# A change to a kernel

A Trainium2 kernel in raw Bass. Each change is traced through the code before it is run; then its result is given, and at the end why.

## The inputs

From the reference program:

~~~python
D_MODEL = 1024
BATCH = 1
SEQ = 256
DEPTH = 2
CTX_LEN = 256
GRID_W = 64
N_MIXERS = 4
Q_BLOCK = 128
ROPE_THETA = 10000.0
NORM_EPS = 1e-6
N_MOD = 9
D_FF = 2816
NEG_INF = -1e30
DA_QK_DIM = 64
DA_HEADS = D_MODEL // (2 * DA_QK_DIM)
DA_V_DIM = 2 * DA_QK_DIM
DA_QKV = 2 * DA_HEADS * 2 * DA_QK_DIM + DA_HEADS * DA_V_DIM
GA_HEAD_DIM = 128
GA_HEADS = D_MODEL // GA_HEAD_DIM
GA_KV_HEADS = 2
MLA_HEADS = 16
MLA_Q_RANK = 256
MLA_KV_RANK = 128
MLA_NOPE_DIM = 64
MLA_ROPE_DIM = 32
MLA_V_DIM = 64
SWA_HEAD_DIM = 64
SWA_HEADS = D_MODEL // SWA_HEAD_DIM
SWA_KV_HEADS = 2
WINDOW = 128
BAND = Q_BLOCK + 2 * WINDOW
DEPTH_2 = 1
HEAD_DIM = 64
DSA_GROUPS = ((128, 1), (512, 4), (2048, 16))
DSA_HEADS_PER_GROUP = 4
DSA_HEADS = DSA_HEADS_PER_GROUP * len(DSA_GROUPS)
MOBA_HEADS = 8
MOBA_BLOCK = 256
MOBA_TOPK = 3
MOBA_Q_CHUNK = 64
D_FF_2 = ((8 * D_MODEL // 3 + 127) // 128) * 128
DSA_WIDTH = DSA_HEADS * HEAD_DIM
MOBA_WIDTH = MOBA_HEADS * HEAD_DIM
EPS = 1e-6
NEG = -1e30
def setup_inputs(seed=0):
    out = dict(first_inputs(seed))
    for name, value in second_inputs(seed + 1).items():
        if name != "x":
            out[name + "_2"] = value
    return out
def setup_inputs(seed=0):
    import zlib
    import numpy as np
    out = dict(_drawn_inputs(seed))
    spreads = {}
    factors = {'da_subln': 4.321,
     'ga_q_norm': 8.0,
     'ga_k_norm': 8.0,
     'norm_ffn1_2': 8.0,
     'norm_mix_2': 8.0,
     'norm_ffn2_2': 23.447,
     'norm_final_2': 8.123}
    for name, (base, spread) in spreads.items():
        noise = np.random.default_rng([zlib.crc32(name.encode()), seed]).standard_normal(out[name].shape)
        drawn = base * np.exp(spread * noise) if base else spread * noise
        out[name] = __import__('jax').numpy.asarray(drawn.astype(out[name].dtype))
    for name, factor in factors.items():
        out[name] = (out[name] * factor).astype(out[name].dtype)
    return out
~~~

## The kernel

This version passes the check below. Parts that the changes do not touch are left out, as marked.

~~~python
import numpy as np
import concourse.bass as bass
import concourse.mybir as mybir
D = 1024
CH = D // 128
CTX, SEQ = 256, 256
TOK = CTX + SEQ
FULL, LAT = slice(0, TOK), slice(CTX, TOK)
DFF = 2816
FCH = DFF // 128
EPS = 1e-6
MASKED = -1e30
GRID_W = 64
# ... lines 14 to 19 stand in the diff
DSA_GROUPS = ((128, 1), (512, 4), (2048, 16))
DSA_HPG = 4
MOBA_HEADS, HEAD64 = 8, 64
LAMBDA_INIT = 0.2
MODS = 9 * CH
# ... lines 25 to 28 left out
COL = {}
# ... lines 30 to 32 left out
    COL[_name] = _at
    _at += _n
NCOL = _at
# ... lines 36 to 41 left out
def sub_blocks():
    spec = [("ffn", FULL, FULL, 0, 0), ("da", FULL, FULL, 0, 1), ("ffn", FULL, FULL, 0, 2),
            ("ffn", FULL, FULL, 1, 0), ("ga", FULL, LAT, 1, 1), ("ffn", LAT, LAT, 1, 2),
            ("ffn", LAT, LAT, None, 0), ("b2", LAT, LAT, None, 1), ("ffn", LAT, LAT, None, 2)]
    ada, at = {}, ADA_FIRST
    for n, body in ((0, (FCH - ADA_FREE) // 2), (2, (FCH - ADA_FREE) // 2), (3, None)):
        out_tiles = sum(ADA_OUT) if body is not None else 0
        body = body if body is not None else (2 * MODS - at) // 4
        ada[n] = (at, body, out_tiles)
# ... lines 51 to 62 stand in the diff
        sums += len(halves(tok_out))
# ... lines 64 to 69 stand in the diff
        out.append(b)
    cols = [TW] * t
    for b in out:
        if b["kind"] == "ffn":
            cols[b["t_out"]:b["t_out"] + 3 * CH] = [128 * (k1 - k0) for k0, k1 in out_parts("ffn")] * CH
# ... lines 75 to 91 left out
def mixer_plan(kind, t0):
# ... lines 93 to 138 left out
    order, turns, ropes, norms, clock, pending = [], 0, 0, 0, 0, []
    heads = done = 0
    def add(op, x):
# ... lines 142 to 158 left out
        u["blocks"] = [(g, kt) for g in range(len(u["set"]["v"])) for kt in range(u["tiles"])]
# ... lines 160 to 168 left out
        it, _, k1 = part
# ... lines 170 to 173 left out
        op, it, _ = pending.pop(n)
# ... lines 175 to 178 left out
        for n, (_, _, due) in enumerate(pending):
# ... lines 180 to 188 left out
    def parts(s):
# ... lines 190 to 203 left out
    for part in lead:
# ... lines 205 to 211 left out
        last = sets[-1]["s"]
# ... lines 213 to 239 left out
        for part in mine[:third]:
# ... lines 241 to 247 left out
        for part in mine[third:2 * third]:
# ... lines 249 to 265 left out
        for part in mine[2 * third:]:
# ... lines 267 to 274 left out
def build(nc, A):
    F32, F32R = mybir.dt.float32, mybir.dt.float32r
    ACT, ALU, AX = mybir.ActivationFunctionType, mybir.AluOpType, mybir.AxisListType
    BLOCKS, COLS = sub_blocks()
# ... lines 279 to 294 left out
    take, _ = region(H0)
    h = take("h", [CH, TOK])
    take, _ = region(U0)
    u_hi, u_lo = take("u_hi", [CH, TOK], F32R), take("u_lo", [CH, TOK], F32R)
    take, _ = region(U0)
    y = take("y", [CH, TOK])
    take, _ = region(U0)
    final = take("final", [CH, SEQ])
    take, _ = region(GU0)
    gu_hi, gu_lo = take("gu_hi", [FCH, TOK], F32R), take("gu_lo", [FCH, TOK], F32R)
    take, _ = region(GU0 + 4 * TOK * 4)
    first_a = take("first_a", [7, D])
    take, _ = region(GU0 + FCH * TOK * 4)
    first_b = take("first_b", [9, D])
    take, _ = region(U0)
    sq_first = take("sq_first", [CH, TOK])
    take, _ = region(U0 + CH * TOK * 4)
    lam_t = take("lam_t", [2, DA_QK])
    take, _ = region(GU0 + (FCH - ADA_FREE) * TOK * 4)
    ada_hi = take("ada_hi", [2, D])
    take, _ = region(GU0 + (2 * FCH - ADA_FREE) * TOK * 4)
    ada_lo = take("ada_lo", [2, D])
    take, _ = region(U0 + CH * TOK * 4)
    ada_out = take("ada_out", [ADA_SLOTS, D])
    take, _ = region(GU0)
# ... lines 320 to 339 left out
    take, _ = region(MIX0 - (2 * SEQ + 2 * 768 + 2 * 768 + 2048) * 4)
    sig_a, sig_b, mg = take("sig_a", [2, SEQ]), take("sig_b", [2, SEQ]), take("mg", [2, SEQ])
    take, _ = region(RING0)
    w_raw, w_hi = take("w_raw", [RING, TW]), take("w_hi", [RING, TW], F32R)
    take, _ = region(RING0)
# ... lines 345 to 347 left out
    col = take("col", [NCOL])
    mcol = take("mcol", [2, 2 * MODS])
    a_col, g_col = take("a_col", [12, CH]), take("g_col", [12, CH])
    ones = take("ones", [128])
    rstd = take("rstd", [TOK])
    sqsum = rstd
    sq = take("sq", [2, TOK])
    s_up = sq
    ada_sum = take("ada_sum", [2, 2])
    silu_c, silu_t = take("silu_c", [2, D]), take("silu_t", [CH, 2])
    stat = take("stat", [4, 8])
    small = take("small", [16])
    assert at[0] <= nc.sbuf_usable_end, at[0] - nc.sbuf_usable_end
    psum = nc.alloc_psum_tensor("psum", [128, 8, 512], F32)
    PVB, SUMS, RSTD = 2, 6, 7
# ... lines 363 to 368 left out
    sem = nc.alloc_semaphore
    raw_landed = [sem(f"raw_landed{i}") for i in range(RING)]
    ada_landed = [sem(f"ada_landed{i}") for i in range(ADA_SLOTS)]
    hi_ready, lo_ready, tile_used = sem("hi_ready"), sem("lo_ready"), sem("tile_used")
    cond_in, tables_in, consts_in, dist_in = sem("cond_in"), sem("tables_in"), sem("consts_in"), sem("dist_in")
    h_in = [sem("h_low_in"), sem("h_high_in")]
    set_up = sem("set_up")
    silu_c_ready, ada_dot, m_done, coefs = sem("silu_c_ready"), sem("ada_dot"), sem("m_done"), sem("coefs")
    silu_t_ready, scale_step = sem("silu_t_ready"), sem("scale_step")
    scale_in, shift_in = [sem(f"scale_in{c}") for c in range(CH)], [sem(f"shift_in{c}") for c in range(CH)]
    first_sq, first_sum, first_rstd = sem("first_sq"), sem("first_sum"), sem("first_rstd")
    shift_sum, shift_ready = sem("shift_sum"), sem("shift_ready")
    lam_sum, lam_exp, lam_ready, lam_step = sem("lam_sum"), sem("lam_exp"), sem("lam_ready"), sem("lam_step")
# ... lines 382 to 387 stand in the diff
    y_evac, ysq_ready, yacc_ready, yss_ready = sem("y_evac"), sem("ysq_ready"), sem("yacc_ready"), sem("yss_ready")
    sqsum_zero, ymul_ready = sem("sqsum_zero"), sem("ymul_ready")
    out_ready, out_done = sem("out_ready"), sem("out_done")
    MS = {}
    for kind in ("da", "ga", "b2"):
        MS[kind] = {name: sem(f"{kind}_{name}") for name in (
# ... lines 394 to 396 left out
    sig_ready, gate_part, gate_sum, mhi_ready, merged_ready = (sem("sig_ready"), sem("gate_part"), sem("gate_sum"),
                                                               sem("mhi_ready"), sem("merged_ready"))
    PAIR0, ADA0 = 2, 2
    def conds(b):
        if b["layer"] is None:
            return [(b["tok"], None)]
        both = [(slice(0, CTX), 2 * b["layer"] + 1), (LAT, 2 * b["layer"])]
        return [x for x in both if b["tok"] in (FULL, x[0])]
# ... lines 405 to 410 left out
    def first_tile(n):
        return first_a[:, n, :] if n < 7 else first_b[:, n - 7, :]
    def u_count(b, p, c):
        return 2 * c + p + 1 if b["n"] == 0 else CH * (b["up"] + p) + c + 1
    def other(tok):
# ... lines 416 to 424 stand in the diff
    def sq_of(c, tok):
# ... lines 426 to 431 stand in the diff
        j, tok, _ = b["pieces"][i]
        if b["split"] and tok == LAT:
            splits = [x for x in BLOCKS if x["split"] and x["n"] < b["n"]]
            return lat_done, sum(len(tail_of(x, LAT)) for x in splits) + tail_of(b, LAT).index(i) + 1
        parts = len(out_parts(b["kind"]))
# ... lines 437 to 442 left out
    def pair_bank(m):
        return PAIR_BANKS[m % 3]
# ... lines 445 to 469 left out
    def pv_bank(kind, s, tok=LAT):
# ... lines 471 to 487 left out
    def _(sp):
# ... lines 489 to 496 left out
        def load(src, t):
            if t >= RING:
                sp.wait_ge(tile_used, t - RING + 1)
            sp.dma_start(w_raw[:, t % RING, 0:COLS[t]], src).then_inc(raw_landed[t % RING], 16)
# ... lines 501 to 505 left out
        sp.dma_start(col[:, :], A["columns"]).then_inc(consts_in, 16)
# ... lines 507 to 512 left out
        for b in BLOCKS:
            t0 = b["t_body"]
            if b["kind"] == "ffn":
# ... lines 516 to 519 left out
                if body_steps and t0:
                    sp.wait_ge(tile_used, t0)
# ... lines 522 to 527 left out
                for j in range(CH):
# ... lines 529 to 531 left out
                    if out_tiles and j < len(ADA_OUT):
                        sp.wait_ge(tile_used, b["t_out"])
                        sp.wait_ge(m_done, first)
                        for x in range(sum(ADA_OUT[:j]), sum(ADA_OUT[:j + 1])):
                            load_ada("output", first + x, x % ADA_SLOTS)
            elif b["kind"] == "b2":
                load_whole(A["b2_qkv"], t0, 0, RING)
                sp.wait_ge(tile_used, t0)
# ... lines 540 to 549 left out
        for half in range(2):
            sp.wait_ge(out_ready, 4 * half + 4)
            c = slice(4 * half, 4 * half + 4)
            sp.dma_start(A["out"][:, c, :], final[:, c, :]).then_inc(out_done, 16)
        sp.wait_ge(out_done, 32)
    @block.gpsimd
    def _(pool):
# ... lines 557 to 563 stand in the diff
            last.then_inc(lo_ready, 1)
        def rests(t, end):
            for n in range(t, end):
                rest(n)
        rests(0, N_TILES)
    @block.scalar
    def _(act):
        logs = [0]
        scalar = nc.scalar
        def head(t):
            slot, cols = t % RING, COLS[t]
            act.wait_ge(raw_landed[slot], 16 * (t // RING + 1))
            scalar.activation(w_hi[:, slot, 0:cols], w_raw[:, slot, 0:cols], ACT.Copy).then_inc(hi_ready, 1)
        def tile_done(t):
            act.wait_ge(tile_used, t + 1)
        made = [0]
        def heads_to(t):
            while made[0] <= min(t, N_TILES - 1):
                head(made[0])
                made[0] += 1
        def refill(t):
            heads_to(t + AHEAD)
        def rstd_of(out, ss, scale, ready, freed=None, log=None):
# ... lines 587 to 595 left out
            scalar.activation(out, log, ACT.Exp, scale=-0.5).then_inc(ready, 1)
        act.wait_ge(cond_in, 16)
        scalar.preload_act_table_set(SILU_SET)
        scalar.activation(silu_t[:, :, :], silu_t[:, :, :], ACT.Silu).then_inc(silu_t_ready, 1)
# ... lines 600 to 608 left out
        def rstd_h(nb, p, tok):
            act.wait_ge(hss_ready, nb["np"] + p + 1)
            total, kept = psum[:, RSTD, tok], rstd[:, tok]
            out, log = (kept, total) if nb.get("raw") else (total, kept)
            rstd_of(out, psum[:, SUMS, tok], 1.0 / D, rstd_h_ready, log=log)
        def rstd_y(b, p, tok):
            act.wait_ge(yss_ready, b["gp"] + p + 1)
            rstd_of(psum[:, SUMS, tok], psum[:, SUMS, tok], 1.0 / D, rstd_y_ready, log=rstd[:, tok])
# ... lines 617 to 623 stand in the diff
                scalar.activation(u_hi[:, c, tok], v1[:, c % 4, tok], ACT.Copy).then_inc(uhi_ready, 1)
            else:
                (_, m), = conds({**nb, "tok": tok})
                scalar.activation(u_hi[:, c, tok], v1[:, c % 4, tok], ACT.Identity, bias=shift_of(nb, m, c))\
                      .then_inc(uhi_ready, 1)
        def first_norm(b):
            heads_to(0)
            act.wait_ge(consts_in, 32)
            scalar.activation(silu_c[:, :, :], silu_c[:, :, :], ACT.Silu).then_inc(silu_c_ready, 1)
# ... lines 633 to 639 left out
            for c in range(CH):
                act.wait_ge(shift_sum, c + 1)
                bias = COL["ada_b"] + c
                scalar.activation(mcol[:, :, c:c + 1], psum[:, SUMS + c % 2, 0:2].rearrange("p (c o) -> p c o", o=1),
                                  ACT.Identity, bias=col[:, bias:bias + 1]).then_inc(shift_ready, 1)
                act.wait_ge(shift_ready, c + 1)
                for p, tok in enumerate(halves(FULL)):
                    u_high(b, p, tok, c)
                heads_to(min(c + 2, 5))
# ... lines 649 to 656 stand in the diff
            def at(point):
                i = late_piece(b, point)
                if i is not None:
                    piece_square(b, i)
                if b["split"] and point in HEADS_AT:
# ... lines 662 to 682 left out
        def ffn_body(b):
            tok, f, t0 = b["tok"], b["f"], b["t_body"]
            scalar.preload_act_table_set(SILU_SET)
            for m in range(FCH):
                gate, up, j = t0 + 2 * m, t0 + 2 * m + 1, m % 2
# ... lines 688 to 700 stand in the diff
            t_end = b["t_out"] + b["out_tiles"]
            if b["split"]:
                mine = [i for i in range(len(pieces)) if i not in tail_of(b, halves(FULL)[1])]
                for i in mine:
                    j, tok, _ = pieces[i]
# ... lines 706 to 710 left out
                    for p in range(len(parts)):
                        t = b["t_out"] + len(parts) * j + p
                        tile_done(t)
                        if p == len(parts) - 1:
                            piece_square(b, i)
# ... lines 716 to 721 stand in the diff
                    tile_done(t)
                    if b["layer"] is not None and p == len(parts) - 1:
                        piece_square(b, i)
                    refill(t)
                if b["layer"] is None:
# ... lines 727 to 729 left out
        def mixer(b):
# ... lines 731 to 733 left out
            scale = {"da": DA_QK ** -0.5, "ga": GA_DIM ** -0.5, "b2": 1.0}[kind]
            normed, last_oss = 0, None
            ss_turn = {}
            def evacuate(x):
# ... lines 738 to 740 left out
                if x["norm"]:
                    if x["sq"] >= 2:
                        act.wait_ge(S["turn_ready"], ss_turn[x["sq"] - 2] + 1)
                    ss_turn[x["sq"]] = x["turn"]
                    scalar.activation(dst, src, ACT.Copy)
                    scalar.activation(n_sq[:, x["sq"] % 2, x["tok"]], src, ACT.Square).then_inc(S["proj_evac"], 1)
                else:
                    s = HEAD64 ** -0.5 if kind == "b2" and x["what"] == "q" else 1.0
                    scalar.activation(dst, src, ACT.Copy, scale=s).then_inc(S["proj_evac"], 1)
                refill(x["t"])
            for op, x, turn in order:
# ... lines 752 to 757 left out
                elif op == "ss":
                    act.wait_ge(S["turn_ready"], turn + 1)
                    if normed:
                        act.wait_ge(S["normed"], normed)
                    normed += 1
                    rstd_of(rs[:, x["tok"]], psum[:, TURN[turn % 2], x["tok"]], 1.0 / GA_DIM, S["rs_ready"], turn_freed(S, turn))
                elif op == "S":
# ... lines 765 to 769 left out
                    for m in range(2 if kind == "da" else 1):
# ... lines 771 to 774 left out
                        scalar.activation(prob[:, U % 2, m * 512:m * 512 + n], src, ACT.Exp,
                                          bias=stat[:, U % 4, 2 + m:3 + m], scale=scale,
                                          accum_out=stat[:, U % 4, 4 + m:5 + m]).then_inc(S["exp_done"], 1)
                elif op == "T":
                    u, a, e = x
                    act.wait_ge(S["turn_ready"], turn + 1)
                    scalar.activation(probT[:, u["U"] % 2, a * 128:e * 128], psum[:, TURN[turn % 2], 0:(e - a) * 128],
                                      ACT.Copy).then_inc(turn_freed(S, turn)[0], 1)
# ... lines 783 to 806 left out
        def gates(b):
            scalar.preload_act_table_set(SIG_SET)
            t0 = b["t_body"] + 30
# ... lines 810 to 828 left out
    def _(dve):
        vec = nc.vector
# ... lines 831 to 833 left out
        vec.memset(ones[:, :], 1.0).then_inc(set_up, 1)
        vec.memset(eps, EPS).then_inc(set_up, 1)
        for c in range(1, CH):
# ... lines 837 to 840 left out
            vec.tensor_tensor(sq_first[:, c, :] if c == CH - 1 else total, sq_first[:, 0, :] if c == 1 else total,
                              sq_first[:, c, :], ALU.add).then_inc(first_sum, 1)
        dve.wait_ge(consts_in, 32)
        for m in range(2):
            l0 = COL["lambda"] + 2 * m * DA_QK
            vec.tensor_tensor_reduce(out=lam_t[:, m, :], in0=col[:, l0:l0 + DA_QK], in1=col[:, l0 + DA_QK:l0 + 2 * DA_QK],
                                     scale=1.0, scalar=0.0, op0=ALU.mult, op1=ALU.add,
# ... lines 848 to 856 left out
        def ada(tile, n, junk):
            dve.wait_ge(m_done, n - 1)
# ... lines 859 to 864 left out
            bias = COL["ada_b"] + n
            vec.tensor_scalar(mcol[:, :, n:n + 1], ada_sum[:, n % 2, :].rearrange("p (c o) -> p c o", o=1),
                              col[:, bias:bias + 1], None, ALU.add).then_inc(m_done, 1)
# ... lines 868 to 870 left out
        def ada_finish(n0, n1):
            dve.wait_ge(m_done, n1)
            for layer in range(2):
                for part in range(3):
                    scale, gate = (MODS * layer + (3 * part + w) * CH for w in (1, 2))
                    pre = COL["norm_g"] + (6 * layer + 2 * part) * CH
                    post = pre + CH
                    for c in range(2):
                        n = 3 * (2 * layer + c) + part
                        if n0 < scale + CH <= n1:
                            vec.scalar_tensor_tensor(out=a_col[:, n, :], in0=mcol[:, c, scale:scale + CH], scalar=1.0,
                                                     in1=col[:, pre:pre + CH], op0=ALU.add, op1=ALU.mult).then_inc(coefs, 1)
                            n_coefs[0] += 1
                        if n0 < gate + CH <= n1:
                            vec.scalar_tensor_tensor(out=g_col[:, n, :], in0=mcol[:, c, gate:gate + CH],
                                                     scalar=1.0 if part == 1 else 0.5, in1=col[:, post:post + CH],
                                                     op0=ALU.mult, op1=ALU.mult).then_inc(coefs, 1)
# ... lines 888 to 897 stand in the diff
            done = (CH - 1) * (nb["np"] + p) + c - 1
            dve.wait_ge(hsq_ready, CH * (nb["np"] + p) + c + 1)
            if c > 1:
                dve.wait_ge(hacc_ready, done)
            total = psum[:, RSTD, tok]
            out = sq_of(c, tok) if c == CH - 1 else total
            vec.tensor_tensor(out, sq_of(0, tok) if c == 1 else total, sq_of(c, tok), ALU.add).then_inc(hacc_ready, 1)
        def v_part(nb, p, tok, c, r=None):
            (_, m), = conds({**nb, "tok": tok})
            vec.scalar_tensor_tensor(out=v1[:, c % 4, tok], in0=h[:, c, tok], scalar=norm_gain(nb, m, c),
                                     in1=psum[:, RSTD, tok] if r is None else r[:, tok],
                                     op0=ALU.mult, op1=ALU.mult).then_inc(v1_ready, 1)
        def u_low(nb, p, tok, c):
# ... lines 911 to 917 stand in the diff
            else:
                last = vec.scalar_tensor_tensor(out=u_lo[:, c, tok], in0=v1[:, c % 4, tok], scalar=shift_of(nb, m, c),
                                                in1=u_hi[:, c, tok].bitcast(F32), op0=ALU.add, op1=ALU.subtract)
            last.then_inc(ulo_ready, 1)
        def residual_mul(b, p, tok, c):
            if c >= 2:
                dve.wait_ge(h_ready, CH * (b["rp"] + p) + c - 1)
            vec.tensor_tensor(psum[:, SUMS + c % 2, other(tok)], y[:, c, tok], psum[:, SUMS, tok], ALU.mult)\
               .then_inc(ymul_ready, 1)
        def residual_add(b, p, tok, c):
            dve.wait_ge(ymul_ready, CH * (b["gp"] + p) + c + 1)
            vec.tensor_tensor(h[:, c, tok], psum[:, SUMS + c % 2, other(tok)], h[:, c, tok], ALU.add).then_inc(h_ready, 1)
# ... lines 930 to 939 stand in the diff
            last.then_inc(y_evac, 1)
        def transition(b, nb):
            def at(point):
                i = late_piece(b, point)
                if i is not None:
                    piece(b, i)
            for p, tok in enumerate(halves(b["tok_out"])):
                here = at if p == 0 else lambda point: None
                if b["layer"] is not None:
                    dve.wait_ge(rstd_y_ready, b["gp"] + p + 1)
                    dve.wait_ge(y_evac, b["pc"] + tail_of(b, tok)[-1] + 1)
# ... lines 951 to 976 left out
        def first_norm(b):
            one_more, g = stat[:, 0, :], COL["norm_g"]
            bias = COL["ada_b"] + CH
            vec.tensor_scalar(one_more, col[:, bias:bias + CH], 1.0, None, ALU.add).then_inc(scale_step, 1)
# ... lines 981 to 999 left out
            dve.sem_inc(m_done, ADA_FIRST)
            dve.wait_ge(lam_exp, 1)
            vec.tensor_tensor(small[:, 6:7], small[:, 5:6], small[:, 4:5], ALU.subtract).then_inc(lam_step, 1)
            dve.wait_ge(lam_step, 1)
            vec.tensor_scalar(neg_lam, small[:, 6:7], -LAMBDA_INIT, None, ALU.add).then_inc(lam_ready, 1)
        def ffn_body(b):
            tok, f = b["tok"], b["f"]
            n0, first, _ = b["ada"]
            for m in range(FCH):
                j = m % 2
                if m < 2 * first:
                    for x in range(2):
                        slot = (2 * m + x) % ADA_SLOTS
                        ada_tile_in(n0 + 2 * m + x, slot)
                        ada(ada_tile("body", slot), n0 + 2 * m + x, SUMS)
                if m == 2 * first - 1:
                    ada_finish(n0, n0 + 4 * first)
                if b["raw"]:
                    if m == 0:
# ... lines 1019 to 1034 stand in the diff
                vec.tensor_tensor(gu_lo[:, m, tok], s_up[:, j, tok], gu_hi[:, m, tok].bitcast(F32), ALU.subtract)\
                   .then_inc(gu_ready, 1)
        def output(b):
            n, tok = b["n"], b["tok_out"]
            if b["layer"] is None:
                nb = BLOCKS[n + 1] if n + 1 < len(BLOCKS) else END
                weight = 1.0 if b["part"] == 1 else 0.5
                for i, (j, _, bank) in enumerate(b["pieces"]):
                    dve.wait_ge(*piece_end(b, i))
                    vec.scalar_tensor_tensor(out=h[:, j, tok], in0=psum[:, bank, tok], scalar=weight,
                                             in1=h[:, j, tok], op0=ALU.mult, op1=ALU.add).then_inc(h_ready, 1)
                    if j:
                        hacc(nb, 0, LAT, j - 1)
                        if nb.get("raw"):
                            u_low(nb, 0, LAT, j - 1)
# ... lines 1050 to 1055 stand in the diff
            for i, (j, part, _) in enumerate(b["pieces"]):
                if b["split"] and i in tail_of(b, halves(FULL)[1]):
                    continue
                if b["ada"][2] and j < len(ADA_OUT) and part == FULL:
                    for x in range(sum(ADA_OUT[:j]), sum(ADA_OUT[:j + 1])):
# ... lines 1061 to 1065 left out
        def mixer(b):
# ... lines 1067 to 1069 left out
            scale = {"da": DA_QK ** -0.5, "ga": GA_DIM ** -0.5, "b2": 1.0}[kind]
# ... lines 1071 to 1074 left out
            def combine(u):
# ... lines 1076 to 1079 left out
                vec.reciprocal(stat[:, U % 4, 6:6 + maps], stat[:, U % 4, 4:4 + maps]).then_inc(S["recip"], 1)
# ... lines 1081 to 1084 left out
                if kind != "da":
                    vec.tensor_scalar(out, prob[:, U % 2, 0:n], stat[:, U % 4, 6:7], None, ALU.mult).then_inc(S["pc_ready"], 1)
# ... lines 1087 to 1091 left out
                vec.scalar_tensor_tensor(out=out, in0=prob[:, U % 2, 512:512 + n], scalar=stat[:, U % 4, 7:8],
                                         in1=prob[:, U % 2, 0:n], op0=ALU.mult, op1=ALU.add).then_inc(S["pc_ready"], 1)
# ... lines 1094 to 1098 left out
            for op, x, turn in order:
                if op == "ss":
# ... lines 1101 to 1103 left out
                    vec.scalar_tensor_tensor(out=item_stage(x), in0=item_stage(x), scalar=gain, in1=rs[:, x["tok"]],
                                             op0=ALU.mult, op1=ALU.mult).then_inc(S["normed"], 1)
                elif op == "rot":
                    if x["norm"]:
                        dve.wait_ge(S["normed"], x["norm_n"])
# ... lines 1109 to 1112 left out
                    vec.tensor_tensor(rope_b[:, :], psum[:, TURN[turn % 2], 0:SEQ], sin, ALU.mult).then_inc(turn_freed(S, turn)[0], 1)
                    dve.wait_ge(*turn_freed(S, turn))
                    vec.tensor_tensor(latents(x), rope_a[:, :], rope_b[:, :], ALU.add).then_inc(S["qk_ready"], 1)
# ... lines 1116 to 1168 left out
                elif op == "oss":
# ... lines 1170 to 1172 left out
                    vec.tensor_tensor(o_raw[:, tok], o_raw[:, tok], rs[:, tok], ALU.mult).then_inc(S["on_ready"], 1)
# ... lines 1174 to 1176 left out
        def gates(b):
            t0 = b["t_body"] + 30
            for j in range(CH):
                bank = 4 * (j % 2)
                dve.wait_ge(sig_ready, 2 * j + 2)
                dve.wait_ge(tile_used, t0 + 3 * j + 3)
# ... lines 1183 to 1186 left out
                vec.tensor_tensor(mg[:, j % 2, :], sig_a[:, j % 2, :], sig_b[:, j % 2, :], ALU.add).then_inc(gate_sum, 1)
# ... lines 1188 to 1202 left out
        for c in range(CH):
            g = COL["norm2"] + 3 * CH + c
            vec.scalar_tensor_tensor(out=final[:, c, :], in0=h[:, c, LAT], scalar=col[:, g:g + 1], in1=psum[:, RSTD, LAT],
                                     op0=ALU.mult, op1=ALU.mult).then_inc(out_ready, 1)
    @block.tensor
    def _(pe):
        mm = nc.tensor.matmul
        pe.wait_ge(set_up, 2)
        def blocks(slot, out, moving, ks, first=0, start=True, stop=True, ready=None, rest_ready=None):
            for n, k in enumerate(ks):
                if ready is not None:
                    ready(k)
                w = slice((first + n) * 128, (first + n + 1) * 128)
                x_hi, x_lo = moving(k)
                mm(out, w_hi[:, slot, w], x_hi, start=start and n == 0, stop=False)
                mm(out, w_lo[:, slot, w], x_hi, start=False, stop=False)
                if rest_ready is not None:
                    rest_ready(k)
                last = mm(out, w_hi[:, slot, w], x_lo, start=False, stop=stop and n == len(ks) - 1)
            return last
        def split(t):
            pe.wait_ge(lo_ready, t + 1)
# ... lines 1225 to 1234 stand in the diff
            tok = tok or halves(FULL)[p]
            pe.wait_ge(hacc_ready, (CH - 1) * (nb["np"] + p + 1))
            mm(psum[:, SUMS, tok], ones[:, :], sq_of(CH - 1, tok), start=True, stop=True).then_inc(hss_ready, 1)
        def normed(tok):
            return lambda k: (u_hi[:, k, tok], u_lo[:, k, tok])
        def keep_clock(bank, count=8):
            for _ in range(count):
                mm(psum[:, bank, 0:128], ones[:, :], ones[:, :], start=True, stop=True)
        def u_chunk(b, p):
            return {"ready": lambda k: pe.wait_ge(uhi_ready, u_count(b, p, k)),
                    "rest_ready": lambda k: pe.wait_ge(ulo_ready, u_count(b, p, k))}
        def first_phase(b, tiles, extra=()):
            before = BLOCKS[b["n"] - 1] if b["n"] else None
            split = before is not None and before["split"]
            parts = halves(b["tok"])
            waited = set()
            def run(p, t, bank, ks):
# ... lines 1252 to 1258 stand in the diff
                if p == len(parts) - 1:
                    full = [i for i, (_, _, tok) in enumerate(tiles) if tok == b["tok"]]
                    return len(tiles) - n if n == full[-1] else 1
                return 0
            def done(last, count):
                if count:
                    last.then_inc(tile_used, count)
            if before is not None and before["layer"] is None and b["raw"]:
                for a, e in ((0, 2), (2, 4)):
                    for k in range(CH):
                        for t, bank, _ in tiles[a:e]:
                            last = run(0, t, bank, [k])
                            if k == CH - 1:
                                last.then_inc(tile_used, 1)
                return
            for a, e in ((0, 2), (2, 4)):
                if a and split:
                    pe.wait_ge(y_evac, before["pc"] + len(before["pieces"]) - 2)
# ... lines 1277 to 1290 left out
            for n, (t, bank, _) in enumerate(extra):
                if split and n == 0:
                    pe.wait_ge(y_evac, before["pc"] + len(before["pieces"]))
# ... lines 1294 to 1300 left out
            full = [(n, t, bank) for n, (t, bank, tok) in enumerate(tiles) if tok == b["tok"]]
# ... lines 1302 to 1306 left out
            for t, bank, _ in extra:
                run(1, t, bank, range(CH)).then_inc(tile_used, 1)
        def start_phase(b, tiles):
            pe.wait_ge(silu_t_ready, 1)
            pe.wait_ge(first_sum, CH - 1)
            mm(psum[:, SUMS, :], ones[:, :], sq_first[:, CH - 1, :], start=True, stop=True).then_inc(first_sum, 1)
# ... lines 1313 to 1322 left out
            def run(t, bank, tok, k):
# ... lines 1324 to 1327 left out
                if k == CH - 1:
                    last.then_inc(tile_used, 1)
# ... lines 1330 to 1342 left out
        def ffn_body(b):
            tok, t0 = b["tok"], b["t_body"]
            tiles = [(t0 + n, pair_bank(n // 2) + n % 2, tok) for n in range(6)]
            if b["n"] == 0:
                start_phase(b, tiles[:4])
# ... lines 1348 to 1360 stand in the diff
            parts = out_parts(b["kind"])
            if b["kind"] == "ffn":
                ready = lambda k: pe.wait_ge(gu_ready, FCH * b["f"] + k + 1 + PAIR0)
                moving = lambda tok: lambda k: (gu_hi[:, k, tok], gu_lo[:, k, tok])
            elif b["kind"] == "b2":
# ... lines 1366 to 1375 left out
            for i, (j, tok, bank) in enumerate(b["pieces"]):
                early = b["kind"] in ("da", "ga") and j < 2
                prev = bank_before(b, i)
                if prev is not None:
                    if b["layer"] is None:
                        pe.wait_ge(h_ready, CH * b["rp"] + prev + 1)
                    else:
                        pe.wait_ge(y_evac, b["pc"] + prev + 1)
                for p, (k0, k1) in enumerate(parts):
# ... lines 1385 to 1403 left out
                    if not (b["split"] and tok == LAT):
                        last.then_inc(tile_used, 1)
                    elif ends:
                        last.then_inc(lat_done, 1)
        def mixer(b):
# ... lines 1409 to 1424 left out
            for op, x, turn in order:
# ... lines 1426 to 1495 left out
                elif op == "PV":
# ... lines 1497 to 1510 left out
                    for n, (g, kt) in enumerate(x["blocks"]):
                        half = FULL if kind != "da" else LAT if x["qt"] >= 2 else slice(0, CTX)
# ... lines 1513 to 1541 left out
        def gates(b):
            t0 = b["t_body"] + 30
# ... lines 1544 to 1580 left out
def _tables():
# ... lines 1582 to 1602 left out
    parts = []
# ... lines 1604 to 1612 left out
def kernel(**inputs):
    import concourse.bacc as bacc
    from concourse.bass_utils import run_bass_kernel_spmd
    I = {k: np.asarray(v) for k, v in inputs.items()}
    tables, dist, slopes = _tables()
    col = np.concatenate([
# ... lines 1619 to 1656 left out
~~~

## The check

Each version is built for the chip and then run in the instruction-level simulator with its race detector on. The run must end, and the outputs must be finite and agree with the reference within bounds. A version can fail by a data race, a semaphore race, a deadlock, NaN or inf, wrong values, a read of memory that it has not written, or a refusal by the build. The simulator fills memory that was never written with NaN and refuses most reads of bytes that still belong to an earlier tile.

## Change 1, to the kernel above

~~~diff
--- before.py
+++ after.py
@@ -14,6 +14,7 @@
 THETA = 10000.0
 RING = 6
 AHEAD = 4
+SHIFT_COLS = 2
 TW = 1024
 DA_HEADS, DA_QK = 8, 64
 GA_HEADS, GA_KV, GA_DIM = 8, 2, 128
@@ -51,12 +52,12 @@
         at += 4 * body + out_tiles
     assert at == 2 * MODS
     body_tiles = {"ffn": 2 * FCH, "da": 3 * DA_HEADS, "ga": 2 * GA_KV + GA_HEADS, "b2": 30 + 3 * CH}
-    out, t, f, norms, sums, gated, pieces = [], 0, 0, 0, 0, 0, 0
+    out, t, f, norms, sums, gated, pieces, added = [], 0, 0, 0, 0, 0, 0, 0
     for n, (kind, tok_in, tok_out, layer, part) in enumerate(spec):
         b = {"n": n, "kind": kind, "tok": tok_in, "tok_out": tok_out, "layer": layer, "part": part,
              "t_body": t, "t_out": t + body_tiles[kind], "f": f, "ada": ada.get(n, (0, 0, 0)),
-             "np": norms - 2, "up": norms, "rp": sums, "gp": gated, "pc": pieces, "split": tok_out == FULL,
-             "raw": layer is None and kind == "ffn",
+             "np": norms - 2, "up": norms, "rp": sums, "gp": gated, "pc": pieces, "ac": added, "split": tok_out == FULL,
+             "raw": kind == "ffn" and tok_in == LAT, "shifted": kind == "ffn" and tok_in == LAT and layer is not None,
              "vp": sum(len(halves(x["tok"])) for x in out if not x["raw"]), "rn": sum(x["raw"] for x in out),
              "pieces": out_pieces(kind, tok_out)}
         norms += len(halves(tok_in))
@@ -64,6 +65,7 @@
         if layer is not None:
             gated += len(halves(tok_out))
             pieces += len(b["pieces"])
+            added += len(b["pieces"]) - (not b["split"])
         b["out_tiles"] = 3 * CH if kind == "ffn" else CH
         t = b["t_out"] + b["out_tiles"]
         f += kind == "ffn"
@@ -382,6 +384,7 @@
     h_ready, hsq_ready, hacc_ready, hss_ready = sem("h_ready"), sem("hsq_ready"), sem("hacc_ready"), sem("hss_ready")
     lat_done = sem("lat_done")
     ln_done, rstd_h_ready, rstd_y_ready = sem("ln_done"), sem("rstd_h_ready"), sem("rstd_y_ready")
+    shift_hi, shift_lo, bias_in = sem("shift_hi"), sem("shift_lo"), sem("bias_in")
     v1_ready, uhi_ready, ulo_ready = sem("v1_ready"), sem("uhi_ready"), sem("ulo_ready")
     gate_scaled, up_scaled = sem("gate_scaled"), sem("up_scaled")
     silu_ready, g_ready, ghi_ready, gu_ready = sem("silu_ready"), sem("g_ready"), sem("ghi_ready"), sem("gu_ready")
@@ -416,9 +419,20 @@
         return slice(0, CTX) if tok == LAT else LAT
     def v_count(b, p, c):
         return 2 * c + p + 1 if b["n"] == 0 else CH * (b["vp"] + p) + c + 1
-    def plain_gain(b, c):
-        g = COL["norm2"] + b["part"] * CH + c
-        return col[:, g:g + 1]
+    def norm_gain(b, m, c):
+        if m is None:
+            g = COL["norm2"] + b["part"] * CH + c
+            return col[:, g:g + 1]
+        return a_col[:, 3 * m + b["part"], c:c + 1]
+    def raw_gain(b, c):
+        (_, m), = conds({**b, "tok": LAT})
+        return norm_gain(b, m, c)
+    def columns_of(b, tok):
+        return slice(tok.start - SHIFT_COLS, tok.stop) if b["shifted"] else tok
+    def shifts_of(b):
+        n = MODS * b["layer"] + 3 * b["part"] * CH
+        (_, m), = conds(b)
+        return mcol[:, m % 2, n:n + CH].rearrange("p (c o) -> p c o", o=1)
     def shift_of(b, m, c):
         n = MODS * b["layer"] + 3 * b["part"] * CH + c
         return mcol[:, m % 2, n:n + 1]
@@ -426,6 +440,8 @@
         return sq[:, c % 2, tok]
     def tail_of(b, half):
         return [i for i, (_, tok, _) in enumerate(b["pieces"]) if tok == half]
+    def summed(b, i):
+        return b["ac"] + min(i + 1, len(b["pieces"]) - (not b["split"]))
     def bank_before(b, i):
         return max((k for k in range(i) if b["pieces"][k][2] == b["pieces"][i][2]), default=None)
     def piece_end(b, i):
@@ -557,7 +573,7 @@
         def rest(t):
             slot, cols = t % RING, COLS[t]
             pool.wait_ge(hi_ready, t + 1)
-            step = TW // 4 if any(0 <= t - b["t_body"] < RING for b in BLOCKS) else cols
+            step = TW // 4 if any(0 <= t - b["t_body"] < RING + b["raw"] for b in BLOCKS) else cols
             for a in range(0, cols, step):
                 w = slice(a, a + step)
                 last = pool.tensor_tensor(w_lo[:, slot, w], w_raw[:, slot, w], w_hi[:, slot, w].bitcast(F32), ALU.subtract)
@@ -617,7 +633,7 @@
         def u_high(nb, p, tok, c):
             if nb["raw"]:
                 act.wait_ge(h_ready, CH * (nb["np"] + p) + c + 1)
-                scalar.activation(u_hi[:, c, tok], h[:, c, tok], ACT.Identity, scale=plain_gain(nb, c)).then_inc(uhi_ready, 1)
+                scalar.activation(u_hi[:, c, tok], h[:, c, tok], ACT.Identity, scale=raw_gain(nb, c)).then_inc(uhi_ready, 1)
                 return
             act.wait_ge(v1_ready, v_count(nb, p, c))
             if nb["layer"] is None:
@@ -649,8 +665,8 @@
         def piece_square(b, i):
             _, tok, bank = b["pieces"][i]
             act.wait_ge(*piece_end(b, i))
-            if b["pc"] + i >= 2:
-                act.wait_ge(yacc_ready, b["pc"] + i - 1)
+            if b["ac"] + i >= 2:
+                act.wait_ge(yacc_ready, summed(b, i - 2))
             scalar.activation(sq[:, i % 2, tok], psum[:, bank, tok], ACT.Square).then_inc(ysq_ready, 1)
         def transition(b, nb):
             t0 = nb["t_body"] if nb["n"] < len(BLOCKS) else N_TILES
@@ -688,13 +704,20 @@
                 tile_done(gate)
                 if b["raw"]:
                     act.wait_ge(gate_scaled, FCH * b["rn"] + m + 1)
-                    scalar.activation(s_up[:, j, tok], s_up[:, j, tok], ACT.Silu).then_inc(silu_ready, 1)
+                    if b["shifted"]:
+                        act.wait_ge(bias_in, 2 * m + 1)
+                    if b["shifted"]:
+                        scalar.activation(s_up[:, j, tok], s_up[:, j, tok], ACT.Silu, bias=stat[:, m % 4, 0:1]).then_inc(silu_ready, 1)
+                    else:
+                        scalar.activation(s_up[:, j, tok], s_up[:, j, tok], ACT.Silu).then_inc(silu_ready, 1)
                 else:
                     act.wait_ge(gu_ready, FCH * f + m + 1)
                     scalar.activation(s_up[:, j, tok], psum[:, pair_bank(m), tok], ACT.Silu).then_inc(silu_ready, 1)
                 refill(gate)
                 tile_done(up)
                 refill(up)
+                if b["raw"] and m == 0:
+                    heads_to(t0 + 7)
             scalar.preload_act_table_set(EXP_SET)
         def output(b):
             parts, pieces = out_parts(b["kind"]), b["pieces"]
@@ -716,6 +739,10 @@
                         heads_to(min(t + AHEAD, t_end - 1))
                 return
             nb = BLOCKS[b["n"] + 1] if b["n"] + 1 < len(BLOCKS) else END
+            if nb.get("shifted"):
+                act.wait_ge(m_done, 2 * MODS)
+                for x in range(CTX - SHIFT_COLS, CTX):
+                    scalar.activation(u_hi[:, :, x:x + 1], shifts_of(nb), ACT.Copy).then_inc(shift_hi, 1)
             for i, (j, tok, _) in enumerate(pieces):
                 for p in range(len(parts)):
                     t = b["t_out"] + len(parts) * j + p
@@ -888,10 +915,6 @@
                             n_coefs[0] += 1
             if n_coefs[0]:
                 dve.wait_ge(coefs, n_coefs[0])
-        def norm_gain(b, m, c):
-            if m is None:
-                return plain_gain(b, c)
-            return a_col[:, 3 * m + b["part"], c:c + 1]
         def hacc(nb, p, tok, c):
             if c == 0:
                 return
@@ -911,7 +934,7 @@
             (_, m), = conds({**nb, "tok": tok})
             dve.wait_ge(uhi_ready, u_count(nb, p, c))
             if nb["raw"]:
-                last = vec.scalar_tensor_tensor(out=u_lo[:, c, tok], in0=h[:, c, tok], scalar=plain_gain(nb, c),
+                last = vec.scalar_tensor_tensor(out=u_lo[:, c, tok], in0=h[:, c, tok], scalar=raw_gain(nb, c),
                                                 in1=u_hi[:, c, tok].bitcast(F32), op0=ALU.mult, op1=ALU.subtract)
             elif nb["layer"] is None:
                 last = vec.tensor_tensor(u_lo[:, c, tok], v1[:, c % 4, tok], u_hi[:, c, tok].bitcast(F32), ALU.subtract)
@@ -930,10 +953,11 @@
         def piece(b, i):
             j, tok, bank = b["pieces"][i]
             dve.wait_ge(*piece_end(b, i))
-            dve.wait_ge(ysq_ready, b["pc"] + i + 1)
-            if b["pc"] + i:
-                dve.wait_ge(yacc_ready, b["pc"] + i)
-            vec.tensor_tensor(sqsum[:, tok], sqsum[:, tok], sq[:, i % 2, tok], ALU.add).then_inc(yacc_ready, 1)
+            if b["split"] or i + 1 < len(b["pieces"]):
+                dve.wait_ge(ysq_ready, b["pc"] + i + 1)
+                if b["ac"] + i:
+                    dve.wait_ge(yacc_ready, b["ac"] + i)
+                vec.tensor_tensor(sqsum[:, tok], sqsum[:, tok], sq[:, i % 2, tok], ALU.add).then_inc(yacc_ready, 1)
             for part, m in conds({**b, "tok": tok}):
                 gate = g_col[:, 3 * m + b["part"], j:j + 1]
                 last = vec.tensor_scalar(y[:, j, part], psum[:, bank, part], gate, None, ALU.mult)
@@ -1019,16 +1043,25 @@
                         dve.wait_ge(rstd_h_ready, b["np"] + 1)
                     dve.wait_ge(tile_used, b["t_body"] + 2 * m + 1)
                     dve.wait_ge(gu_ready, FCH * f + m - 2 + 1 + PAIR0)
+                    if b["shifted"]:
+                        vec.tensor_copy(stat[:, m % 4, 0:1], psum[:, pair_bank(m), CTX - 1:CTX]).then_inc(bias_in, 1)
                     vec.tensor_tensor(s_up[:, j, tok], psum[:, pair_bank(m), tok], rstd[:, tok], ALU.mult)\
                        .then_inc(gate_scaled, 1)
                     dve.wait_ge(tile_used, b["t_body"] + 2 * m + 2)
                     up = psum[:, pair_bank(m) + 1, tok]
+                    if b["shifted"]:
+                        vec.tensor_copy(stat[:, m % 4, 1:2], psum[:, pair_bank(m) + 1, CTX - 1:CTX]).then_inc(bias_in, 1)
                     vec.tensor_tensor(up, up, rstd[:, tok], ALU.mult).then_inc(up_scaled, 1)
                     dve.wait_ge(up_scaled, FCH * b["rn"] + m + 1)
                 dve.wait_ge(silu_ready, FCH * f + m + 1)
                 dve.wait_ge(tile_used, b["t_body"] + 2 * m + 2)
-                vec.tensor_tensor(s_up[:, j, tok], s_up[:, j, tok], psum[:, pair_bank(m) + 1, tok], ALU.mult)\
-                   .then_inc(g_ready, 1)
+                if b["shifted"]:
+                    dve.wait_ge(bias_in, 2 * m + 2)
+                    vec.scalar_tensor_tensor(out=s_up[:, j, tok], in0=psum[:, pair_bank(m) + 1, tok], scalar=stat[:, m % 4, 1:2],
+                                             in1=s_up[:, j, tok], op0=ALU.add, op1=ALU.mult).then_inc(g_ready, 1)
+                else:
+                    vec.tensor_tensor(s_up[:, j, tok], s_up[:, j, tok], psum[:, pair_bank(m) + 1, tok], ALU.mult)\
+                       .then_inc(g_ready, 1)
                 dve.wait_ge(g_ready, FCH * f + m + 1 + PAIR0)
                 vec.tensor_copy(gu_hi[:, m, tok], s_up[:, j, tok]).then_inc(ghi_ready, 1)
                 dve.wait_ge(ghi_ready, FCH * f + m + 1)
@@ -1050,6 +1083,11 @@
                 if nb.get("raw"):
                     u_low(nb, 0, LAT, CH - 1)
                 return
+            if n + 1 < len(BLOCKS) and BLOCKS[n + 1]["shifted"]:
+                dve.wait_ge(shift_hi, SHIFT_COLS)
+                for x in range(CTX - SHIFT_COLS, CTX):
+                    vec.tensor_tensor(u_lo[:, :, x:x + 1], shifts_of(BLOCKS[n + 1]), u_hi[:, :, x:x + 1].bitcast(F32),
+                                      ALU.subtract).then_inc(shift_lo, 1)
             vec.memset(sqsum[:, tok], 0.0).then_inc(sqsum_zero, 1)
             dve.wait_ge(sqsum_zero, n + 1)
             n1 = b["ada"][0] + 4 * b["ada"][1]
@@ -1225,10 +1263,16 @@
             return t % RING
         def y_sum(b, p):
             tok = halves(b["tok_out"])[p]
-            pe.wait_ge(yacc_ready, b["pc"] + tail_of(b, tok)[-1] + 1)
+            last = tail_of(b, tok)[-1]
+            pe.wait_ge(yacc_ready, summed(b, last))
             if last_norm(b, p):
                 pe.wait_ge(rstd_h_ready, last_norm(b, p))
-            mm(psum[:, SUMS, tok], ones[:, :], sqsum[:, tok], start=True, stop=True).then_inc(yss_ready, 1)
+            if b["split"]:
+                mm(psum[:, SUMS, tok], ones[:, :], sqsum[:, tok], start=True, stop=True).then_inc(yss_ready, 1)
+                return
+            mm(psum[:, SUMS, tok], ones[:, :], sqsum[:, tok], start=True, stop=False)
+            pe.wait_ge(ysq_ready, b["pc"] + last + 1)
+            mm(psum[:, SUMS, tok], ones[:, :], sq[:, last % 2, tok], start=False, stop=True).then_inc(yss_ready, 1)
         def last_norm(b, p):
             return BLOCKS[b["n"] + 1]["np"] + p
         def h_sum(nb, p, tok=None):
@@ -1252,7 +1296,7 @@
                 if p == 0 and t not in waited:
                     waited.add(t)
                     pe.wait_ge(lo_ready, t + 1)
-                half = parts[p]
+                half = columns_of(b, parts[p])
                 return blocks(t % RING, psum[:, bank, half], normed(half), ks, first=ks[0], start=ks[0] == 0,
                               stop=ks[-1] == CH - 1, **u_chunk(b, p))
             def ends(n, p):
@@ -1348,13 +1392,17 @@
             elif tok == FULL:
                 first_phase(b, tiles[:4], tiles[4:])
             else:
+                if b["shifted"]:
+                    pe.wait_ge(shift_hi, SHIFT_COLS)
+                    pe.wait_ge(shift_lo, SHIFT_COLS)
                 first_phase(b, tiles[:4])
                 if b["raw"]:
                     h_sum(b, 0, LAT)
             for m in range(3 if tok == FULL and b["n"] else 2, FCH):
                 pe.wait_ge(g_ready, FCH * b["f"] + m)
                 for n in range(2):
-                    blocks(split(t0 + 2 * m + n), psum[:, pair_bank(m) + n, tok], normed(tok), range(CH)).then_inc(tile_used, 1)
+                    wide = columns_of(b, tok)
+                    blocks(split(t0 + 2 * m + n), psum[:, pair_bank(m) + n, wide], normed(wide), range(CH)).then_inc(tile_used, 1)
             pe.wait_ge(g_ready, FCH * b["f"] + 20 + PAIR0)
         def output(b):
             n = b["n"]
~~~

### Trace

1. The hunks in order:
   - `SHIFT_COLS = 2`.
   - `sub_blocks`: block 5 (ffn, LAT, layer 1) becomes `raw` and `shifted`; a counter `ac` appears.
   - Semaphores `shift_hi`, `shift_lo`, `bias_in`.
   - Helpers `norm_gain`, `raw_gain`, `columns_of`, `shifts_of`, `summed`.
   - Pool `rest` uses 256-column steps for one more tile in raw blocks.
   - ACT `u_high` scales by `raw_gain`.
   - ACT `piece_square` waits on `summed`.
   - ACT `ffn_body`: Silu bias from `stat`, and `heads_to(t0 + 7)`.
   - ACT `output`: shifts go into `u_hi` columns 254 and 255.
   - DVE: `norm_gain` moves out, `u_low` uses `raw_gain`, `piece` skips sum and wait for the last LAT piece.
   - DVE `ffn_body`: two bias copies and a fused up step. DVE `output`: the low parts of the shifts.
   - PE: `y_sum` in two matmuls, 258-column moving operands, shift waits.

2. The algebra. Block 5 has `conds` = (LAT, 2), so `raw_gain` reads `a_col[:, 8, c]`. `ada_finish` writes n = 3*(2*1+0)+2 = 8, a match. `shifts_of` reads `mcol[:, 0, 72+48 : 72+56]`, the same column as `shift_of`. The product for columns 256 to 511 is W·(gain·h), times rstd, and column 255 gives W·shift. Silu gets it as bias; up gets it through `op0=ALU.add`. The values are right.

3. Do the shift columns survive? `y` and `u_hi` both start at U0, so `y[:, c, 254:256]` is the same memory. Block 4 has tok_out LAT, so `y[:, j, part]` writes 256 to 511 only. `u_lo` shares bytes with `ada_out`, yet block 4 has `ada` (0,0,0) and the ada tiles end with block 3. ACT waits `m_done` for 2*MODS. DVE waits `shift_hi` 2, then raises `shift_lo` to 2, and PE waits for both. The mixer regions in lines 320 to 339 are left out.

4. Matmul shape. The output is `psum[:, bank, 254:512]`, 258 fp32 columns, 1032 bytes inside one 2 KiB bank. The start matmul covers the same columns as the later ones, so column 255 is overwritten and then accumulated. DVE reads it after `tile_used`. Both `first_phase` and the m = 2..21 loop use `columns_of`.

5. `bias_in`: for m = 0 the gate copy makes 1 and the up copy makes 2; at m = 10, 21 and 22; at m = 21, 43 and 44. ACT waits 2m+1 and DVE waits 2m+2. Slot `stat[:, m % 4]` is rewritten at m+4, after DVE has waited `silu_ready` and `g_ready` for m. The fused op has one PSUM tensor input, `in0`; `in1` is SBUF. Closed by `dve.wait_ge(bias_in, 2 * m + 2)`.

6. Raw counters. Block 5 has rn 0, block 6 has rn 1 and block 8 has rn 2. `gate_scaled` for block 5 runs 1 to 22 and block 6 starts at 23. `vp` leaves block 5 out, and block 5 makes no v1. `rstd` is also `sqsum`: the memset in `output` of block 5 follows every rstd read on DVE, the last fenced by `up_scaled`. The transition from a gated block to a raw one already runs from block 5 to block 6 in the passing code; its lines 951 to 976 are left out.

7. Weight ring. After m = 0, ACT has waited for `tile_used` t0+2. Head t0+7 needs the load that waits for tile_used t0+7-6+1 = t0+2, and the slot's former tile is t0+1, done. No cycle. Pool's step of 256 divides 1024.

8. Counts of the sum. A LAT block has eight pieces and adds seven. `summed(b, 5)` = ac+6 guards square 7. `summed(b, 7)` = ac+min(8,7) = ac+7 guards the first `y_sum` matmul. `ysq_ready` still rises eight times, and PE waits pc+8 before it reads `sq[:, 1, tok]`. The second matmul has start=False on the same columns, so it adds. The next writer of `sq` is the h square, behind `h_ready`, `rstd_y_ready` and `yss_ready`. Values and counts close.

9. What went with the skipped block in `piece`? For i = 7 of a LAT block, `dve.wait_ge(ysq_ready, b["pc"] + i + 1)` is gone. That wait fenced the read of `sq`, and it also put ACT's Square of the bank before DVE's evacuation of it. What remains on DVE is `dve.wait_ge(*piece_end(b, i))`, then `tensor_scalar(y[:, j, part], psum[:, bank, part], gate, ...)`. ACT does `act.wait_ge(*piece_end(b, i))`, a wait on `yacc_ready` for piece 5, then `activation(sq[:, 1, tok], psum[:, bank, tok], ACT.Square)`.

10. Does anything else order the two? ACT's `yacc_ready` wait concerns piece 5 and is met early. DVE's earlier `ysq_ready` wait was for piece 6. For piece 7 both wake on the same increment, read columns 256 to 511 of one bank on all partitions, and run together. The Trainium skill (PSUM — Partial Sum Buffer) states that ScalarE and VectorE reading one bank and quadrant at once is a collision, reads against reads included, with wrong data for the readers. This happens in blocks 4 and 5.

11. Could a later writer also pass ACT's read? `y_evac` no longer implies the Square of piece 7. The next block's matmuls need `uhi_ready`, which follows h, `rstd_y` and `y_sum` with its `ysq_ready` wait, so that path is fenced. Any filler matmul in the left-out lines cannot be judged.

12. Elsewhere the code keeps ACT and DVE apart per bank: each other piece is squared before it is evacuated, and the non-raw ffn gives ACT the gate bank and DVE the up bank. The new bias copies are DVE reads after `tile_used`, with ACT on `s_up` in SBUF.

13. Weighing. The shift columns, biases, counters and ring close. The one open place is the last LAT piece, where two engines read one PSUM bank with nothing between them, on every schedule. No value depends on it if reads alone are tolerated, so some doubt remains. The forecast is an unordered PSUM bank conflict, first met at the last output piece of block 4.

Verdict before the run: it fails with a data race (chance of passing: 45 in 100).

### Result

The version failed with a data race.

~~~text
PsumBankConflict: PSUM bank conflict (core 0): Activation READ(psum) and the earlier DVE READ(psum) both use PSUM bank 5, partitions 0-31, and nothing orders them: the earlier instruction is DVE instruction #1779 and engine Activation is only synchronized with DVE instructions through #1775.
Prior Instruction I-9409 : DVE TensorScalarPtr wait:S[tile_used]>=256 out=[dt.float32@y_52_set+3840:[[4096, 128], [1, 256]]] in=[dt.float32@psum_set+2816:[[4096, 128], [1, 256]], dt.float32@g_col_95_set+63:[[96, 128], [1, 1]]] op0=AluOpType.mult reverse0=False op1=AluOpType.bypass reverse1=False apply_transpose=False is_tensor_scalar_addr=False is_scalar_tensor_tensor=False is_tensor_tensor_scan=False negate_second_output=False  update:S[y_evac]++1
Current Instruction I-4629 : ACT Activation wait:S[yacc_ready]>=50 out=[dt.float32@sq_98_set+768:[[1024, 128], [1, 256]]] in=[dt.float32@psum_set+2816:[[4096, 128], [1, 256]], 0, 1, 0] func=ActivationFunctionType.Square  update:S[ysq_ready]++1
  Fil
~~~

## Trying a fix

Steps 9 and 10 found this. The message's two bank 5 reads are DVE's `y_evac` evacuation and ACT's Square after `yacc_ready` >= 50. `piece` must again wait for that Square on `ysq_ready`, also for the last LAT piece, while still skipping its addition.

~~~diff
--- before.py
+++ after.py
@@ -954,6 +954,6 @@
             j, tok, bank = b["pieces"][i]
             dve.wait_ge(*piece_end(b, i))
+            dve.wait_ge(ysq_ready, b["pc"] + i + 1)
             if b["split"] or i + 1 < len(b["pieces"]):
-                dve.wait_ge(ysq_ready, b["pc"] + i + 1)
                 if b["ac"] + i:
                     dve.wait_ge(yacc_ready, b["ac"] + i)
~~~

DVE's evacuation of piece 7 now follows ACT's Square in blocks 4 and 5, and `y_evac` implies that Square again. No cycle arises: Square 7 waits only for its tile and for the sum of piece 5. The counts are unchanged, since `ysq_ready` rises eight times per LAT block. What remains is a fault that the first one hid in block 5: the shift columns, `bias_in`, or the left-out transition lines. Chance of passing: 85 in 100.

The patched version passed the check.

The patched version passed in the simulator; it was not run on a chip. The run confirms that the moved wait orders ACT's Square before DVE's evacuation of piece 7, and none of the remaining risks in the forecast showed. The patch cures the fault in blocks 4 and 5. It gives up the overlap of those two reads, which was the fault itself, and keeps the skipped sum.

## Why change 1 failed

The deciding rule comes from the message and from the PSUM page of the Trainium skill: ScalarE and VectorE reads of one bank and quadrant at the same time are a `PSUM_COLLISION`, mostly with wrong data. In the kernel before the change, the unconditional `ysq_ready` wait in `piece` protected the last LAT piece. A chip would be harmed whenever the reads overlap; not run.

The trace in hindsight. The forecast of the trace was right. Steps 9 and 10 decided it and hold. Recounted: `a_col` index 8, `mcol` start 120, 258 columns or 1032 bytes, `bias_in` 43 and 44 at m = 21, the load's wait of t0+2, seven sums for eight pieces, and `sq` slot 1.

Steps 3, 6 and 11 leave regions, transition lines and filler matmuls that are not printed. The patched version differs from the failing one only in the place of this wait, and its pass settles for the simulator the doubts over shift columns, biases, the split `y_sum` and the ring. Block 5 had the same gap, since `piece` serves both blocks; no run tested it alone.

To carry over. When a change skips an instruction together with the wait in front of it, check whether that wait also kept two engines off one PSUM bank and quadrant in the instructions that stay. Two reads of one bank and quadrant by different engines need an order too.
